# A change to a kernel

A Trainium2 kernel in raw Bass. Each change is traced through the code before it is run; then its result is given, and at the end why.

## The inputs

From the reference program:

~~~python
D_MODEL = 1024
BATCH = 1
SEQ = 128
DEPTH = 1
DEC_BATCH = 1
DEC_SEQ = 1024
PAST_LEN = 256
GRID_W = 64
MIX_WIDTH = D_MODEL
HG_WIDTH = MIX_WIDTH // 2
HG_HEAD_DIM = 128
HG_HEADS = HG_WIDTH // HG_HEAD_DIM
ATT_WIDTH = MIX_WIDTH - HG_WIDTH
HEAD_DIM = 64
N_HEADS = ATT_WIDTH // HEAD_DIM
N_KV_HEADS = 2
KV_WIDTH = N_KV_HEADS * HEAD_DIM
IN_WIDTH = 5 * HG_WIDTH + ATT_WIDTH + 2 * KV_WIDTH
D_FF = 128 * ((8 * D_MODEL // 3 + 127) // 128)
CHUNK = 16
Q_BLOCK = 128
ROPE_THETA = 10000.0
N_MOD = 9
ALPHA = (2.0 * DEPTH) ** 0.25
BETA = (8.0 * DEPTH) ** -0.25
LN_EPS = 1e-6
RMS_EPS = 1e-6
f32 = jnp.float32
kernel_name = "hymba_hgrn2_gqa_macaron_deepnorm_prefix_dit_step"
_drawn_inputs = setup_inputs
def setup_inputs(seed: int = 0) -> dict:
    key = jax.random.key(seed)
    ks = jax.random.split(key, 24)
    nrm = lambda k, shape, scale: scale * jax.random.normal(k, shape, f32)
    d = D_MODEL
    col_scale = jnp.ones((IN_WIDTH,), f32)
    col_scale = col_scale.at[HG_WIDTH:2 * HG_WIDTH].set(BETA).at[IN_WIDTH - KV_WIDTH:].set(BETA)
    return {
        "x_prompt": nrm(ks[0], (BATCH, SEQ, d), 1.0),
        "x_sample": nrm(ks[1], (DEC_BATCH, DEC_SEQ, d), 1.0),
        "cache_k": nrm(ks[2], (DEC_BATCH, DEPTH, PAST_LEN, N_KV_HEADS, HEAD_DIM), 1.0),
        "cache_v": nrm(ks[3], (DEC_BATCH, DEPTH, PAST_LEN, N_KV_HEADS, HEAD_DIM), 0.5),
        "state_hgrn_fwd": nrm(ks[4], (DEC_BATCH, DEPTH, HG_HEADS, HG_HEAD_DIM, HG_HEAD_DIM), 0.5),
        "state_hgrn_bwd": nrm(ks[5], (DEC_BATCH, DEPTH, HG_HEADS, HG_HEAD_DIM, HG_HEAD_DIM), 0.5),
        "c": nrm(ks[6], (DEC_BATCH, d), 1.0),
        "c_ctx": nrm(ks[7], (d,), 1.0),
        "w_mod": nrm(ks[8], (DEPTH, d, N_MOD * d), 0.5 * d ** -0.5),
        "b_mod": nrm(ks[9], (DEPTH, N_MOD * d), 0.02),
        "w_ffn1_in": nrm(ks[10], (DEPTH, d, 2 * D_FF), BETA * d ** -0.5),
        "w_ffn1_out": nrm(ks[11], (DEPTH, D_FF, d), BETA * D_FF ** -0.5),
        "w_ffn2_in": nrm(ks[12], (DEPTH, d, 2 * D_FF), BETA * d ** -0.5),
        "w_ffn2_out": nrm(ks[13], (DEPTH, D_FF, d), BETA * D_FF ** -0.5),
        "w_in": nrm(ks[14], (DEPTH, d, IN_WIDTH), d ** -0.5) * col_scale,
        "w_out": nrm(ks[15], (DEPTH, MIX_WIDTH, d), BETA * MIX_WIDTH ** -0.5),
        "q_norm_g": 1.0 + nrm(ks[16], (DEPTH, HEAD_DIM), 0.05),
        "k_norm_g": 1.0 + nrm(ks[17], (DEPTH, HEAD_DIM), 0.05),
        "hg_norm_g": 1.0 + nrm(ks[18], (DEPTH, HG_WIDTH), 0.05),
        "lb_logits_fwd": nrm(ks[19], (DEPTH + 1, HG_WIDTH), 0.5),
        "lb_logits_bwd": nrm(ks[20], (DEPTH + 1, HG_WIDTH), 0.5),
        "ln_g": 1.0 + nrm(ks[21], (DEPTH, 3, d), 0.05),
        "ln_b": nrm(ks[22], (DEPTH, 3, d), 0.02),
    }
def setup_inputs(seed=0):
    import zlib
    import numpy as np
    out = dict(_drawn_inputs(seed))
    spreads = {}
    factors = {'cache_k': 8.0,
     'cache_v': 8.0,
     'state_hgrn_fwd': 8.0,
     'state_hgrn_bwd': 8.0,
     'w_ffn1_in': 3.286,
     'w_ffn1_out': 3.288,
     'w_ffn2_in': 3.384,
     'w_ffn2_out': 3.376,
     'q_norm_g': 8.0,
     'hg_norm_g': 8.0}
    for name, (base, spread) in spreads.items():
        noise = np.random.default_rng([zlib.crc32(name.encode()), seed]).standard_normal(out[name].shape)
        drawn = base * np.exp(spread * noise) if base else spread * noise
        out[name] = __import__('jax').numpy.asarray(drawn.astype(out[name].dtype))
    for name, factor in factors.items():
        out[name] = (out[name] * factor).astype(out[name].dtype)
    return out
~~~

## The kernel

This version passes the check below. Parts that the changes do not touch are left out, as marked.

~~~python
from contextlib import ExitStack
import numpy as np
import concourse.bass as bass
from concourse import mybir
ALU = mybir.AluOpType
ACT = mybir.ActivationFunctionType
F32 = mybir.dt.float32
F16 = mybir.dt.float16
F32R = mybir.dt.float32r
I32 = mybir.dt.int32
AX_X = mybir.AxisListType.X
P = 128
D = 1024
KT = D // P
N_LAT, N_CTX = 1024, 128
TOK = N_LAT + N_CTX
NT = TOK // P
CTX_T = N_LAT // P
CH = 384
NCH = TOK // CH
TPC = CH // P
FF = 2816
NB = FF // P
GB = 2
NG = NB // GB
HGW = 512
HGH = 4
NH, NKV, DH = 8, 2, 64
# ... lines 29 to 31 left out
GRID_W = 64
N_MOD = 9
ALPHA = 2.0 ** 0.25
EPS = 1e-6
# ... lines 36 to 38 left out
SCAN = 32
# ... lines 40 to 47 left out
    def __init__(self, nc, base):
        self.nc, self.at = nc, base
# ... lines 50 to 55 left out
class Chain:
    def __init__(self, eng, sem):
        self.eng, self.sem, self.n = eng, sem, 0
    def __call__(self, ins):
        self.n += 1
        ins.then_inc(self.sem, 1)
        self.eng.wait_ge(self.sem, self.n)
class LoopChain(Chain):
    def begin(self, i, per, before=0):
# ... lines 65 to 71 left out
def power_of_two(nc, link, bound, q, s):
    link(nc.vector.tensor_scalar(q.bitcast(I32), bound.bitcast(I32), EXPONENT, None, ALU.bitwise_and))
    link(nc.vector.tensor_scalar(q, q, TINY, FULL, ALU.max, ALU.mult))
    link(nc.vector.reciprocal(s, q))
def spread_max(nc, K, out, column):
    return nc.tensor.matmul(out, column.broadcast_to([P, P]), K.ident[:], start=True, stop=True)
def largest(nc, out, x):
    return nc.vector.tensor_reduce(out, x, AX_X, ALU.max, apply_absolute_value=True)
class Feed:
    def __init__(self, K, ctx, nc, tag, src, tmp, banks, scale_i, shift_i, chunks=((0, 3), (3, 6), (6, 9))):
        self.K, self.nc, self.src, self.tmp, self.banks = K, nc, src, tmp, banks
        self.scale_i, self.shift_i, self.chunks = scale_i, shift_i, chunks
        sem = lambda n: K.semaphore(f"{tag}_{n}")
        self.turned, self.affine, self.hi, self.lo = sem("turned"), sem("affine"), sem("feed_hi"), sem("feed_lo")
# ... lines 86 to 99 left out
        K, nc, nb = self.K, self.nc, len(self.banks)
# ... lines 101 to 114 left out
    def scale(self, act, chunks=None):
# ... lines 116 to 118 left out
        K, nc = self.K, self.nc
# ... lines 120 to 127 left out
class Norm:
    def __init__(self, K, ctx, nc, tag, place, ln_i, gate_i, res_src, out_dst, gB, bB, xo, before=None):
        self.K, self.nc, self.ln_i, self.gate_i = K, nc, ln_i, gate_i
        self.res_src, self.out_dst, self.gB, self.bB, self.xo = res_src, out_dst, gB, bB, xo
        sem = lambda n: K.semaphore(f"{tag}_{n}")
        self.gate = place(f"{tag}_gate_rows", [P, 2, D])
        self.xs = place(f"{tag}_residual", [P, D])
        self.before = before
        if before is not None:
            self.gR, self.bR = place(f"{tag}_residual_ln_g", [P, D]), place(f"{tag}_residual_ln_b", [P, D])
        self.st = place(f"{tag}_stats", [P, 2, 6])
        self.mv = place(f"{tag}_meanvar", [P, NT, 2])
        self.rs = place(f"{tag}_rstd", [P, NT])
        self.half = place(f"{tag}_minus_half", [P, 1])
        self.gates, self.rows = sem("gate_rows_loaded"), sem("ln_rows_loaded")
        self.res, self.res_used = sem("residual_loaded"), sem("residual_used")
        self.chain, self.bn, self.rstd, self.z = sem("norm_chain"), sem("bn_done"), sem("rstd_done"), sem("z_done")
        self.pool_chain, self.xo_done, self.stored = sem("pool_chain"), sem("xo_done"), sem("x_stored")
    def load(self, sp, affine_free):
        K = self.K
# ... lines 148 to 165 left out
    def start(self, dve):
        self.link = Chain(dve, self.chain)
        if self.before is not None:
            dve.wait_ge(self.gates, 64)
            for rows in (self.gR, self.bR):
                self.link(self.nc.vector.tensor_scalar(rows[:], rows[:], ALPHA, None, ALU.mult))
    def sums(self, dve, t, Y, src=None, freed=None, inv=None):
# ... lines 173 to 198 left out
    def unit(self, dve, t, Y):
        dve.wait_ge(self.bn, t + 1)
        dve.wait_ge(self.rstd, t + 1)
        nc = self.nc
        nc.vector.tensor_scalar(Y[:, t, :], Y[:, t, :], self.mv[:, t, 0:1], self.rs[:, t:t + 1],
                                ALU.subtract, ALU.mult).then_inc(self.z, 1)
        if t == 0:
            dve.wait_ge(self.rows, 32)
        else:
            dve.wait_ge(self.stored, 16 * t)
        dve.wait_ge(self.z, t + 1)
        self.link(nc.vector.tensor_tensor(self.xo, Y[:, t, :], self.gB, ALU.mult))
        nc.vector.tensor_tensor(self.xo, self.xo, self.bB, ALU.add).then_inc(self.xo_done, 1)
    def pool(self, gp):
        nc = self.nc
        link = Chain(gp, self.pool_chain)
        link(nc.gpsimd.memset(self.half[:], -0.5))
        def rstd(t):
            gp.wait_ge(self.bn, t + 1)
            link(nc.gpsimd.tensor_scalar(self.rs[:, t:t + 1], self.mv[:, t, 1:2], EPS, None, ALU.add))
            nc.gpsimd.tensor_tensor(self.rs[:, t:t + 1], self.rs[:, t:t + 1], self.half[:], ALU.pow).then_inc(self.rstd, 1)
        for t in range(NT):
            rstd(t)
class Modulation:
    ROWS = (2, 5, 8)
    ORDER = (2, 3, 4, 6, 7, 5, 8)
    STEPS = 2 * KT
    picks = 10
    def __init__(self, K, nc, place, banks):
        self.K, self.nc = K, nc
        sem = lambda n: K.semaphore(f"mod_{n}")
# ... lines 230 to 232 left out
        self.row = place("gate_row", [4, 512])
# ... lines 234 to 246 left out
        self.w_used, self.chain, self.mod_ok, self.x_in = (sem(n) for n in ("w_used", "chain", "mod_ok", "x_in"))
# ... lines 248 to 250 left out
        self.summed, self.row_copied, self.row_out, self.late_read, self.late_ok = (
            sem(n) for n in ("summed", "row_copied", "rows_stored", "late_columns_read", "late_scaled"))
        self.w_mod = K.w_mod[0].rearrange("(k p) n -> p k n", p=P)
    def load_parameters(self, sp):
        K, rows1, rows2 = self.K, self.rows1, self.rows2
# ... lines 256 to 293 left out
        nc, K = self.nc, self.K
        link = Chain(gp, self.picked)
# ... lines 296 to 305 left out
        nc, K = self.nc, self.K
# ... lines 307 to 326 left out
    def sum_up(self, pe, n):
# ... lines 328 to 330 left out
        if m in self.ROWS:
            half = int(m == 5)
# ... lines 333 to 335 left out
        else:
            at = 16 * (3, 4, 6, 7).index(m)
# ... lines 338 to 347 left out
        K = self.K
# ... lines 349 to 356 left out
    def group(self, i):
        return self.K.mod[:, i * KT:(i + 1) * KT, :]
# ... lines 359 to 361 left out
        nc, K = self.nc, self.K
        self.link = link = Chain(dve, self.chain)
# ... lines 364 to 372 left out
        nc, K, link, bounds = self.nc, self.K, self.link, self.bounds
# ... lines 374 to 385 left out
    def step(self, dve, n):
# ... lines 387 to 389 left out
        load = 4 * g + k // 2
# ... lines 391 to 408 left out
        nc, K, M, link, bounds, ncol = self.nc, self.K, self.K.mod, self.link, self.bounds, self.ncol
# ... lines 410 to 435 left out
        nc, K, link, bounds = self.nc, self.K, self.link, self.bounds
# ... lines 437 to 443 left out
class Projections:
    CHUNKS = ((0, 1), (1, 3), (3, 6), (6, 9))
    W, NP, NH10 = 256, 3, NH + NKV
    def __init__(self, K, nc, place, banks, ring_at, odd_at, out_at):
        self.K, self.nc = K, nc
        W, NP, NH10 = self.W, self.NP, self.NH10
        sem = lambda n: K.semaphore(f"qkv_{n}")
# ... lines 451 to 455 left out
        self.part = [fixed(f"ffn1_gated_{i}", [P, D], out_at + 4096 * i) for i in range(2)]
# ... lines 457 to 460 left out
        self.gate = place("ffn1_gate_rows", [P, 2, D])
        self.rmax, self.wmax, self.wq, self.ws, self.winv = (
            place(f"qkv_w_{n}", [P, NP]) for n in ("row_max", "max", "unit", "scale", "inverse"))
        self.st, self.mv, self.rs = place("ffn1_stats", [P, 2, 6]), place("ffn1_meanvar", [P, NT, 2]), place("ffn1_rstd", [P, NT])
        self.ss, self.half = place("qkv_square_sums", [P, NT, NH10]), place("minus_half", [P, NH10])
# ... lines 466 to 468 left out
        self.raw_in, self.w_max, self.w_spread, self.w_scale, self.w_hi, self.w_lo = (
            sem(n) for n in ("w_loaded", "w_max", "w_max_spread", "w_scaled", "w_hi", "w_lo"))
        self.gates, self.res, self.res_used = sem("gates_loaded"), [sem("residual_even"), sem("residual_odd")], sem("residual_used")
        self.chain, self.bn, self.rstd, self.z, self.stored = (
            sem(n) for n in ("chain", "bn_done", "norm_rstd", "z_done", "z_stored"))
        self.acc, self.left, self.consts, self.squared, self.summed, self.qk_rstd, self.roped, self.pchain, self.cached = (
            sem(n) for n in ("accumulated", "left_psum", "consts", "squared", "summed", "rstd", "roped", "pool_chain", "cache_stored"))
# ... lines 476 to 493 left out
    def store(self, sp, old_h_read):
        K = self.K
# ... lines 496 to 513 left out
        nc, K, feed, W = self.nc, self.K, self.feed, self.W
# ... lines 515 to 572 left out
        nc, K, W, feed = self.nc, self.K, self.W, self.feed
# ... lines 574 to 616 left out
        nc, link = self.nc, self.link
# ... lines 618 to 626 left out
    def start(self, dve):
        self.link = Chain(dve, self.chain)
    def bracket(self, dve, t):
        nc, Y = self.nc, self.K.Y
        if t == 0:
            dve.wait_ge(self.gates, 32)
        dve.wait_ge(self.res[t % 2], 16 * (t // 2 + 1))
        self.link(nc.vector.tensor_tensor(Y[:, t, :], Y[:, t, :], self.gate[:, int(t == CTX_T), :], ALU.mult))
        nc.vector.scalar_tensor_tensor(Y[:, t, :], self.xs[t % 2][:], ALPHA, Y[:, t, :], ALU.mult, ALU.add).then_inc(self.res_used, 1)
    def vector(self, dve, py, hq, y_ready, y_added, done):
        nc, K, Y, feed, link, NH10 = self.nc, self.K, self.K.Y, self.feed, self.link, self.NH10
        def gated(t):
            part, v = self.part[t % 2], int(t == CTX_T)
            for half in range(2):
                m, cols = 2 * t + half, slice(half * 512, (half + 1) * 512)
# ... lines 642 to 652 left out
        def unit(t):
            dve.wait_ge(self.bn, t + 1)
            dve.wait_ge(self.rstd, t + 1)
            nc.vector.tensor_scalar(Y[:, t, :], Y[:, t, :], self.mv[:, t, 0:1], self.rs[:, t:t + 1],
                                    ALU.subtract, ALU.mult).then_inc(self.z, 1)
# ... lines 658 to 660 left out
        def turned(t):
# ... lines 662 to 669 left out
            A, B = self.ra[:].rearrange("p (h d) -> p h d", d=DH), self.rb[:].rearrange("p (h c s e) -> p h c s e", h=NH10, c=2, s=2)
# ... lines 671 to 731 left out
    def pool(self, gp):
        nc = self.nc
        link = Chain(gp, self.pchain)
        link(nc.gpsimd.memset(self.half[:], -0.5))
        def norm_root(t):
            gp.wait_ge(self.bn, t + 1)
            link(nc.gpsimd.tensor_scalar(self.rs[:, t:t + 1], self.mv[:, t, 1:2], EPS, None, ALU.add))
            nc.gpsimd.tensor_tensor(self.rs[:, t:t + 1], self.rs[:, t:t + 1], self.half[:, 0:1], ALU.pow).then_inc(self.rstd, 1)
        def qk_root(t):
            gp.wait_ge(self.summed, t + 1)
            link(nc.gpsimd.tensor_scalar(self.ss[:, t, :], self.ss[:, t, :], 1.0 / DH, EPS, ALU.mult, ALU.add))
            nc.gpsimd.tensor_tensor(self.ss[:, t, :], self.ss[:, t, :], self.half[:], ALU.pow).then_inc(self.qk_rstd, 1)
        for t in range(5):
            norm_root(t)
        qk_root(0)
        norm_root(5)
        qk_root(1)
        norm_root(6)
        norm_root(7)
# ... lines 751 to 769 stand in the diff
        sa = [place(f"{tag}_silu_{i}", [P, CH]) for i in range(2)]
        rmax, wmax, wq, ws, winv = (place(f"{tag}_win_{n}", [P, 2]) for n in ("row_max", "max", "unit", "scale", "inverse"))
        omax, oq, os_ = (place(f"{tag}_wout_{n}", [P, GB]) for n in ("max", "unit", "scale"))
        hmax = place(f"{tag}_h_max", [P, GB, NCH])
# ... lines 774 to 786 stand in the diff
        w_max, w_spread, w_scale, in_hi, in_lo = (sem(n) for n in ("win_max", "win_max_spread", "win_scaled", "win_hi", "win_lo"))
        out_in = [sem("wout_loaded_even"), sem("wout_loaded_odd")]
        o_scale, out_hi, out_lo = sem("wout_scaled"), sem("wout_hi"), sem("wout_lo")
        au, silu, hprod, h_hi, h_lo = sem("au_ready"), sem("silu_done"), sem("h_done"), sem("h_hi"), sem("h_lo")
        h_max, h_spread, h_scale = sem("h_max"), sem("h_max_spread"), sem("h_scaled")
        y_ready, y_added, chain = sem("y_ready"), sem("y_added"), sem("chain")
# ... lines 793 to 795 left out
        UPG = GB * NCH
        HPG = 2 * NT
        @block.sync
        def _(sp):
            def load_in(blk, par):
                for s in range(2):
                    sp.dma_start(wraw[par][:, s], wi_v[:, s, :, bass.ds(blk * P, P)]).then_inc(raw_in[par], 16)
            def load_out(blk, par):
                sp.dma_start(oraw[par][:], wo_v[:, bass.ds(blk, 1), :]).then_inc(out_in[par], 16)
            def group(i):
                sp.wait_ge(in_lo, i * GB + 2)
                load_in(i * GB + 3, 1)
                sp.wait_ge(in_lo, i * GB + 3)
                load_in(i * GB + 4, 0)
                sp.wait_ge(out_lo, i * GB + GB)
                for b in range(GB):
                    load_out(i * GB + (GB + b), b)
# ... lines 813 to 816 left out
            def first_group(i):
                done = Modulation.STEPS * (i - 1)
# ... lines 819 to 835 left out
                sp.wait_ge(out_lo, i * GB + GB)
# ... lines 837 to 850 left out
            sp.wait_ge(in_lo, 1)
            load_in(2, 0)
            if mod:
                mod.load_base(sp, 0)
                mod.loaded = 0
                late(0)
                for i in range(NG - 2):
# ... lines 858 to 863 stand in the diff
            load_in(NB - 1, 1)
            sp.wait_ge(out_lo, NB - GB)
            for b in range(GB):
                load_out(NB - GB + b, b)
            if mod:
                sp.wait_ge(mod.row_out, 96)
                qkv.load_gates(sp)
# ... lines 871 to 886 stand in the diff
                        if piece is not None and k % 2 == 0:
                            piece(half * KT // 2 + k // 2)
                        for w, a in PASSES:
                            last = nc.tensor.matmul(bank[:, 0:CH], win[b][w][:, half, k, :],
                                                    K.A[a][:, k, c * CH:(c + 1) * CH],
                                                    start=(n == 0), stop=(n == 3 * KT - 1))
                            n += 1
                last.then_inc(au, 1)
            def spread_win(blk, par):
# ... lines 896 to 904 stand in the diff
                for t in range(NT):
                    down_tile(i, t, bank_free)
            def down_tile(i, t, bank_free=None):
                pe.wait_ge(h_lo, i * UPG + GB * (t // TPC + 1))
                for half in range(2):
# ... lines 910 to 912 left out
                    pe.wait_ge(y_added, i * HPG + m + 1)
                    n = 0
                    for b in range(GB):
                        for a, w in PASSES:
                            last = nc.tensor.matmul(py[m % 3], h[a][:, b, t * P:(t + 1) * P],
                                                    wout[w][:, b, half * 512:(half + 1) * 512],
# ... lines 919 to 940 stand in the diff
            def opening_group():
                for k in range(KT):
                    mod.feed.turn_piece(pe, 0, k)
                for c in range(NCH):
                    pe.wait_ge(mod.feed.lo, KT * (c + 1))
# ... lines 946 to 948 left out
                pe.wait_ge(w_scale, 2)
# ... lines 950 to 952 left out
            def first_group(i):
# ... lines 954 to 965 left out
                if 2 <= i <= 8:
                    if mod.ORDER[i - 2] in mod.ROWS:
                        row = mod.ROWS.index(mod.ORDER[i - 2])
                        bank_free = lambda: pe.wait_ge(mod.row_copied, row + 1)
                        pe.wait_ge(y_added, (i - 1) * HPG + 3)
# ... lines 971 to 975 left out
                if i == 9:
                    pe.wait_ge(y_added, (i - 1) * HPG + 3)
                    qkv.spread(pe)
                    bank_free = lambda: pe.wait_ge(qkv.w_scale, 1)
# ... lines 980 to 982 left out
            if mod:
                mod.first_products(pe, spread_first)
                mod.first_spread(pe)
                opening_group()
                for i in range(1, NG):
                    first_group(i)
            else:
                spread_first()
# ... lines 991 to 1003 stand in the diff
                act.wait_ge(w_scale, blk + 1)
                nc.scalar.activation(win[par][0][:], wraw[par][:], ACT.Copy, scale=ws[:, par:par + 1]).then_inc(in_hi, 1)
            def wout_hi(i):
                act.wait_ge(o_scale, i + 1)
                for b in range(GB):
                    nc.scalar.activation(wout[0][:, b, :], oraw[b][:], ACT.Copy, scale=os_[:, b:b + 1]).then_inc(out_hi, 1)
            def hidden_hi(i, par):
                act.wait_ge(h_scale, i + 1)
                for c in range(NCH):
# ... lines 1013 to 1021 stand in the diff
            def group(i, par, first=False, last=False, row=None, weights=False):
                gate(i, 0, 0)
                if not first:
                    hidden_hi(i - 1, 1 - par)
                win_hi(i * GB + 1, 1)
# ... lines 1027 to 1029 left out
                    mod.copy_row(act, row)
                if weights:
                    qkv.weights_hi(act)
                if not last:
                    win_hi(i * GB + 2, 0)
                gate(i, 1, 0)
# ... lines 1036 to 1041 stand in the diff
                mod.feed.scale(act, (2,))
                win_hi(1, 1)
                gate(0, 0, 1)
                gate(0, 0, 2)
                win_hi(2, 0)
                gate(0, 1, 0)
# ... lines 1048 to 1050 left out
            if mod:
# ... lines 1052 to 1055 left out
                for i in range(1, NG):
                    m = mod.ORDER[i - 2] if 2 <= i <= 8 else None
                    group(i, i % 2, last=i == NG - 1, row=mod.ROWS.index(m) if m in mod.ROWS else None, weights=i == 9)
            else:
                win_hi(0, 0)
                group(0, 0, first=True)
                group(1, 1)
# ... lines 1063 to 1071 stand in the diff
            dve.sem_inc(hprod, 2)
            dve.sem_inc(y_added, 3)
            link = LoopChain(dve, chain)
            def win_max(blk, par, n):
                dve.wait_ge(raw_in[par], n * 32 + 32)
                largest(nc, rmax[:, par:par + 1], wraw[par][:].rearrange("p s k n -> p (s k n)")).then_inc(w_max, 1)
# ... lines 1078 to 1081 left out
            def win_scale(blk, par):
                win_power(blk, par)
                nc.vector.tensor_tensor(winv[:, par:par + 1], wq[:, par:par + 1], K.unit_a[:, unit_i:unit_i + 1],
                                        ALU.mult).then_inc(w_scale, 1)
                dve.wait_ge(w_scale, blk + 1)
            def win_lo(blk, par):
                dve.wait_ge(in_hi, blk + 1)
                nc.vector.scalar_tensor_tensor(win[par][1][:], wraw[par][:], ws[:, par:par + 1], win[par][0][:],
                                               ALU.mult, ALU.subtract).then_inc(in_lo, 1)
            def wout_scale(i):
                for b in range(GB):
                    dve.wait_ge(out_in[b], i * 16 + 16)
                    link(largest(nc, omax[:, b:b + 1], oraw[b][:]))
                link(nc.vector.tensor_scalar(oq[:].bitcast(I32), omax[:].bitcast(I32), EXPONENT, None, ALU.bitwise_and))
                link(nc.vector.tensor_scalar(oq[:], oq[:], TINY, FULL, ALU.max, ALU.mult))
                nc.vector.reciprocal(os_[:], oq[:]).then_inc(o_scale, 1)
            def wout_lo(i):
                dve.wait_ge(o_scale, i + 1)
                for b in range(GB):
# ... lines 1101 to 1109 stand in the diff
                                               ALU.mult, ALU.mult).then_inc(hprod, 1)
                dve.wait_ge(hprod, u + 3)
                link(largest(nc, hmax[:, b, c:c + 1], dst))
            def hidden_max(i):
                link(nc.vector.tensor_reduce(hrow[:], hmax[:], AX_X, ALU.max))
                link(nc.vector.tensor_tensor(hrow[:], hrow[:], oq[:], ALU.mult))
                nc.vector.tensor_reduce(htop[:], hrow[:], AX_X, ALU.max).then_inc(h_max, 1)
            def hidden_scale(i, last=False):
                dve.wait_ge(h_spread, i + 1)
                if not last:
                    dve.wait_ge(w_spread, i * GB + (GB + 2))
                link(nc.vector.tensor_reduce(hall[:], h_all, AX_X, ALU.max))
                power_of_two(nc, link, hall[:], hq[:], hs[:])
                nc.vector.tensor_scalar(hfac[:], oq[:], hs[:], None, ALU.mult).then_inc(h_scale, 1)
                dve.wait_ge(h_scale, i + 1)
            def hidden_lo(i, par):
                for c in range(NCH):
                    for b in range(GB):
                        at = slice(c * CH, (c + 1) * CH)
                        dve.wait_ge(h_hi, i * UPG + (c * GB + b + 1))
                        nc.vector.scalar_tensor_tensor(h[1][:, b, at], hf[par][:, b, at], hfac[:, b:b + 1], h[0][:, b, at],
                                                       ALU.mult, ALU.subtract).then_inc(h_lo, 1)
            def add(i, t, fresh=False):
                for half in range(2):
                    m = 2 * t + half
                    dst = Y[:, t, half * 512:(half + 1) * 512]
                    dve.wait_ge(y_ready, i * HPG + m + 1)
                    if fresh:
                        ins = nc.vector.tensor_scalar(dst, py[m % 3], hq[:], None, ALU.mult)
                    else:
                        ins = nc.vector.scalar_tensor_tensor(dst, py[m % 3], hq[:], dst, ALU.mult, ALU.add)
                    ins.then_inc(y_added, 1)
# ... lines 1142 to 1144 left out
            def group(i, par, n, first=False, fresh=False, last=False, at=None, late=None, brackets=False):
# ... lines 1146 to 1191 left out
                if brackets:
                    dve.wait_ge(y_added, i * HPG + 3)
# ... lines 1194 to 1197 left out
                    win_max(i * GB + 3, 1, n + 1)
                if more:
                    steps(at + 11, at + 13)
                if brackets:
                    qkv.bracket(dve, 6)
# ... lines 1203 to 1208 stand in the diff
                win_max(0, 0, 0)
                win_power(0, 0)
                dve.sem_inc(w_scale, 1)
                win_lo(0, 0)
                mod.first_columns(dve)
# ... lines 1214 to 1239 left out
            else:
# ... lines 1241 to 1250 left out
                with dve.Fori(2, NG - 1, 2) as i:
                    link.begin(i, per, link.at - per)
                    group(i, 0, i)
                    link.end()
                    link.begin(i + 1, per, link.at - per)
# ... lines 1256 to 1282 stand in the diff
        sem = lambda n: K.semaphore(f"att_{n}")
        NKT = 2 + NT
        LATK = 2 + CTX_T
        SC = DH ** -0.5
        NPT = 6
        NU = NT * NKV
# ... lines 1289 to 1304 left out
        cache_in, q_twice, v_hi, v_lo, turned, hi, lo, rows = (
# ... lines 1306 to 1317 left out
        first = [sum(tiles[:u]) for u in range(NU + 1)]
# ... lines 1319 to 1332 left out
        def _(sp):
# ... lines 1334 to 1339 left out
        def _(pe):
# ... lines 1341 to 1467 left out
        def _(act):
# ... lines 1469 to 1487 left out
            def exponents(u, s):
# ... lines 1489 to 1493 left out
                nc.scalar.activation(pr[u % 2][s][:, 0:tiles[u] * P], score_view(u, s), ACT.Exp, bias=low[:, u % 2, s:s + 1],
                                     scale=-1.0, accum_out=rsum[:, u % 2, s:s + 1]).then_inc(ex, 1)
# ... lines 1496 to 1543 left out
        def _(dve):
# ... lines 1545 to 1628 left out
        def _(gp):
# ... lines 1630 to 1652 left out
def hgrn_phase(nc, K, place, banks):
    with ExitStack() as ctx:
        sem = lambda n: K.semaphore(f"scan_{n}")
# ... lines 1656 to 1664 left out
        B = [[place(f"scan_buf_{d}_{i}", [P, TOK]) for i in range(4)] for d in range(2)]
        nb = place("scan_norm", [P, TOK])
        S = place("states", [P, NSC, P])
# ... lines 1668 to 1681 left out
        (logf, sums, sums_e, dev, e_dev, factors) = (
            sem(n) for n in ("logf", "sums", "sums_exp", "deviation", "deviation_exp", "factors"))
# ... lines 1684 to 1686 left out
        stored, chain, pchain = sem("states_stored"), sem("chain"), sem("pool_chain")
        first_max, w_turned = K.wide[3][:, 0:5 * P], sem("first_w_max_spread")
        w_max, w_stored, w_spread, w_scale = sem("w_max"), sem("w_max_stored"), sem("w_max_loaded"), sem("w_scaled")
# ... lines 1690 to 1724 left out
        def _(sp):
# ... lines 1726 to 1732 left out
            def load(n, b):
                sp.wait_ge(w_lo, split_at[n - 1, b] + 1)
                sp.dma_start(raw[:, b], wv[:, :, COLS[b] + n * P:COLS[b] + (n + 1) * P]).then_inc(raw_in, 16)
            def spread_max(n, late):
                done = 2 * (n - 1) + late
                a, b = (4, 5) if late else (0, 4)
                sp.wait_ge(w_max, done + 1)
                if done:
                    sp.wait_ge(w_spread, 16 * done)
                flat = K.spread[a:b, :].rearrange("j p -> (j p)")
                sp.dma_start(flat.rearrange("(p j) -> p j", j=b - a), rmax[:, a:b]).then_inc(w_stored, 16)
                sp.wait_ge(w_stored, 16 * (done + 1))
                sp.dma_start(spread[:, a * P:b * P], flat.unsqueeze(0).broadcast_to([P, (b - a) * P])).then_inc(w_spread, 16)
# ... lines 1746 to 1769 left out
        def _(gp):
# ... lines 1771 to 1788 left out
            for h in range(HGH):
# ... lines 1790 to 1792 left out
                for t0, t1 in ((0, 4), (4, NT)):
                    for c in range(CPT):
                        rows = slice(c * SCAN, (c + 1) * SCAN)
# ... lines 1796 to 1798 left out
        def _(pe):
# ... lines 1800 to 1839 left out
            def weights(h, d, r):
                _, Bq, Bi, Bd = B[d]
# ... lines 1842 to 1856 left out
            def outputs(h, d, r):
                _, Bq, Bi, Bd = B[d]
# ... lines 1859 to 1991 left out
            def root(h):
                if h < 0:
                    return
                act.wait_ge(left, ring_at[h, "norm", NCH - 1] + 4)
                nc.scalar.activation(nb[:], nb[:], ACT.Exp, scale=-0.5).then_inc(rs_s, 1)
# ... lines 1997 to 2222 left out
def mix_out_phase(nc, K, place, banks):
    with ExitStack() as ctx:
        sem = lambda n: K.semaphore(f"mixout_{n}")
        Y = K.Y
# ... lines 2227 to 2229 left out
        otop, oall, oq, os_ = (place(f"mixout_o_{n}", [P, 1]) for n in ("top", "all_max", "unit", "scale"))
        tmp = [place(f"mixout_tmp_{i}", [P, CH]) for i in range(2)]
        gB, bB, xo = (place(f"mixout_{n}", [P, D]) for n in ("ln_g_rows", "ln_b_rows", "x_row"))
        norm = Norm(K, ctx, nc, "mixout", place, 1, 5, K.x1_rows, K.x2_rows, gB[:], bB[:], xo[:], before=0)
        feed = Feed(K, ctx, nc, "mixout", Y, tmp, banks[0:4], 7, 6)
        py = K.wide[2:4]
        raw_in = sem("w_loaded")
        o_max, o_spread, o_scale, w_scale, chain = (
            sem(n) for n in ("o_max", "o_max_spread", "o_scaled", "w_scaled", "chain"))
        w_hi, w_lo, o_hi, o_lo, y_ready, y_taken = (sem(n) for n in ("w_hi", "w_lo", "o_hi", "o_lo", "y_ready", "y_taken"))
# ... lines 2240 to 2316 left out
    half = DH // 2
    inv = 10000.0 ** (-np.arange(0, half, 2, dtype=np.float32) / half)
    n = np.arange(N_LAT)
    row = (n // GRID_W).astype(np.float32)[:, None] * inv
# ... lines 2321 to 2326 left out
    def semaphore(self, name):
        self.held.append(self.nc.alloc_semaphore(name))
        return self.held[-1]
# ... lines 2330 to 2334 left out
    K.nc, K.held = nc, []
    place = Plan(nc, (nc.sbuf_base + 63) // 64 * 64)
    K.ident = place("ident", [P, P])
    K.mod = place("mod_cols", [P, 72, 2])
    K.cols = place("param_cols", [P, C_END])
    K.lbd = place("lb_logit_difference", [P, 2, HGH])
    K.unit_a = place("act_units", [P, 8])
    K.A = [place("act_hi", [P, KT, TOK], F16), place("act_lo", [P, KT, TOK], F16)]
    K.o_at = place.at
# ... lines 2344 to 2403 left out
~~~

## The check

Each version is built for the chip and then run in the instruction-level simulator with its race detector on. The run must end, and the outputs must be finite and agree with the reference within bounds. A version can fail by a data race, a semaphore race, a deadlock, NaN or inf, wrong values, a read of memory that it has not written, or a refusal by the build. The simulator fills memory that was never written with NaN and refuses most reads of bytes that still belong to an earlier tile. The race detector takes semaphore waits and drains, with what follows from them, as order. Queue order serves between TensorE's matmuls and transposes, except in the row-tile case below; on another engine it does not order a compute instruction's write after an earlier compute instruction's read, whatever the distance. It also counts as data races, when nothing orders them, two engines on one PSUM bank and 32-partition quadrant, reads included; two matmuls from different row tiles of one tiling mode into one bank and quadrant; and two Pool instructions in which different Q7 cores both read or both write the same 16 partitions, the cores being counted from each operand's start partition. A wait on an engine's compute instruction covers its earlier compute instructions. Most reads of SBUF or PSUM bytes last written under another tensor's name are refused, padding included.

## Change 1, to the kernel above

~~~diff
--- before.py
+++ after.py
@@ -751,19 +751,100 @@
         norm_root(8)
         for t in range(2, NT):
             qk_root(t)
+class Ending:
+    def __init__(self, K, nc, tag, place, ln_i, gate_i, res_src, out_dst):
+        self.K, self.nc, self.ln_i, self.gate_i, self.res_src, self.out_dst = K, nc, ln_i, gate_i, res_src, out_dst
+        sem = lambda n: K.semaphore(f"{tag}_{n}")
+        self.gate, self.res = place(f"{tag}_gate_rows", [P, 2, D]), place(f"{tag}_residual", [P, NT, D])
+        self.gB, self.bB = place(f"{tag}_ln_g_rows", [P, D]), place(f"{tag}_ln_b_rows", [P, D])
+        self.part = [place(f"{tag}_gated_{i}", [P, D]) for i in range(2)]
+        self.st, self.mv, self.rs = place(f"{tag}_stats", [P, 2, 6]), place(f"{tag}_meanvar", [P, NT, 2]), place(f"{tag}_rstd", [P, NT])
+        self.half = place(f"{tag}_minus_half", [P, 1])
+        self.top, self.all, self.q, self.s = (place(f"{tag}_chunk_{n}", [P, NCH]) for n in ("top", "all_max", "unit", "scale"))
+        self.fac, self.row = place(f"{tag}_chunk_factor", [P, NCH, GB]), place(f"{tag}_chunk_row_max", [P, GB])
+        self.rows, self.chain, self.pchain, self.bracketed = sem("rows_loaded"), sem("end_chain"), sem("end_pool_chain"), sem("bracketed")
+        self.summed, self.bn, self.rstd, self.centred, self.unit, self.row_done, self.last_done, self.stored = (
+            sem(n) for n in ("summed", "bn_done", "rstd_done", "centred", "unit_rows", "rows_done", "last_row_done", "rows_stored"))
+    def load(self, sp):
+        K = self.K
+        for v in range(2):
+            sp.dma_start(self.gate[:, v, :], K.mod_rows[v:v + 1, self.gate_i * D:(self.gate_i + 1) * D]
+                         .broadcast_to([P, D])).then_inc(self.rows, 16)
+        sp.dma_start(self.gB[:], K.ln_g[self.ln_i:self.ln_i + 1, :].broadcast_to([P, D])).then_inc(self.rows, 16)
+        sp.dma_start(self.bB[:], K.ln_b[self.ln_i:self.ln_i + 1, :].broadcast_to([P, D])).then_inc(self.rows, 16)
+        for t in range(NT):
+            sp.dma_start(self.res[:, t, :], self.res_src(t)).then_inc(self.rows, 16)
+    def store(self, sp):
+        for t in range(NT):
+            if t < NT - 1:
+                sp.wait_ge(self.row_done, t + 1)
+            else:
+                sp.wait_ge(self.last_done, 1)
+            sp.dma_start(self.out_dst(t), self.K.Y[:, t, :]).then_inc(self.stored, 16)
+        sp.wait_ge(self.stored, 16 * NT)
+    def pool(self, gp, y_added, summed_before):
+        nc, Y = self.nc, self.K.Y
+        link = Chain(gp, self.pchain)
+        link(nc.gpsimd.memset(self.half[:], -0.5))
+        gp.wait_ge(self.rows, 16 * (NT + 4))
+        for t in range(NT):
+            link(nc.gpsimd.tensor_scalar(self.res[:, t, :], self.res[:, t, :], ALPHA, None, ALU.mult))
+        def bracket(t):
+            gp.wait_ge(y_added, summed_before + 2 * t + 2)
+            link(nc.gpsimd.tensor_tensor(Y[:, t, :], Y[:, t, :], self.gate[:, int(t == CTX_T), :], ALU.mult))
+            nc.gpsimd.tensor_tensor(Y[:, t, :], Y[:, t, :], self.res[:, t, :], ALU.add).then_inc(self.bracketed, 1)
+        def root(t):
+            gp.wait_ge(self.bn, t + 1)
+            link(nc.gpsimd.tensor_scalar(self.rs[:, t:t + 1], self.mv[:, t, 1:2], EPS, None, ALU.add))
+            nc.gpsimd.tensor_tensor(self.rs[:, t:t + 1], self.rs[:, t:t + 1], self.half[:], ALU.pow).then_inc(self.rstd, 1)
+        def shift(t):
+            gp.wait_ge(self.unit, t + 1)
+            nc.gpsimd.tensor_tensor(Y[:, t, :], Y[:, t, :], self.bB[:], ALU.add).then_inc(self.row_done, 1)
+        for t in range(NT):
+            bracket(t)
+        for t in range(NT):
+            root(t)
+            if t:
+                shift(t - 1)
+    def start(self, dve):
+        self.link = Chain(dve, self.chain)
+        dve.wait_ge(self.rows, 16 * (NT + 4))
+    def tile(self, dve, t, py, y_ready, y_added, done):
+        nc, Y, link, part, c = self.nc, self.K.Y, self.link, self.part[t % 2], t // TPC
+        for half in range(2):
+            m, cols = 2 * t + half, slice(half * 512, (half + 1) * 512)
+            dve.wait_ge(y_ready, done + m + 1)
+            nc.vector.scalar_tensor_tensor(part[:, cols], py[m % 3], self.q[:, c:c + 1], self.gate[:, int(t == CTX_T), cols],
+                                           ALU.mult, ALU.mult).then_inc(y_added, 1)
+        dve.wait_ge(y_added, done + 2 * t + 5)
+        dve.wait_ge(self.bracketed, t + 1)
+        nc.vector.tensor_tensor(Y[:, t, :], Y[:, t, :], part[:], ALU.add).then_inc(self.summed, 1)
+        dve.wait_ge(self.summed, t + 1)
+        if t:
+            dve.wait_ge(self.bn, t)
+        for h in range(2):
+            link(nc.vector.bn_stats(self.st[:, h, :], Y[:, t, h * 512:(h + 1) * 512]))
+        nc.vector.bn_aggr(self.mv[:, t, :], self.st[:]).then_inc(self.bn, 1)
+        dve.wait_ge(self.bn, t + 1)
+        nc.vector.scalar_tensor_tensor(Y[:, t, :], Y[:, t, :], self.mv[:, t, 0:1], self.gB[:], ALU.subtract, ALU.mult).then_inc(self.centred, 1)
+    def unit_rows(self, act, t):
+        act.wait_ge(self.centred, t + 1)
+        act.wait_ge(self.rstd, t + 1)
+        self.nc.scalar.activation(self.K.Y[:, t, :], self.K.Y[:, t, :], ACT.Copy, scale=self.rs[:, t:t + 1]).then_inc(self.unit, 1)
+    def last_row(self, dve):
+        t, Y = NT - 1, self.K.Y
+        dve.wait_ge(self.centred, NT)
+        dve.wait_ge(self.rstd, NT)
+        self.nc.vector.scalar_tensor_tensor(Y[:, t, :], Y[:, t, :], self.rs[:, t:t + 1], self.bB[:], ALU.mult, ALU.add).then_inc(self.last_done, 1)
 def ffn_phase(nc, K, place, banks, tag, w_in, w_out, res_src, out_dst, gate_i, ln_i, unit_i, first=False):
     with ExitStack() as ctx:
         sem = lambda n: K.semaphore(f"{tag}_{n}")
         Y = K.Y
         win = [[place(f"{tag}_win_{s}_{x}", [P, 2, KT, P], F16) for x in ("hi", "lo")] for s in range(2)]
-        raw_at = place.at
         wraw = [place(f"{tag}_win_raw_{s}", [P, 2, KT, P]) for s in range(2)]
-        gB = nc.alloc_sbuf_tensor_at(f"{tag}_ln_g_rows", [P, D], F32, offset=raw_at)
-        bB = nc.alloc_sbuf_tensor_at(f"{tag}_ln_b_rows", [P, D], F32, offset=raw_at + 4 * D)
         wout = [place(f"{tag}_wout_{x}", [P, GB, D], F16) for x in ("hi", "lo")]
         out_at = place.at
         oraw = [place(f"{tag}_wout_raw_{s}", [P, D]) for s in range(GB)]
-        xo = nc.alloc_sbuf_tensor_at(f"{tag}_x_row", [P, D], F32, offset=out_at)
         hf = [place(f"{tag}_h_{x}", [P, GB, TOK]) for x in ("even", "odd")]
         odd_at = place.at - 4 * GB * TOK
         h = [place(f"{tag}_h_{x}", [P, GB, TOK], F16) for x in ("hi", "lo")]
@@ -774,13 +855,13 @@
         hrow = place(f"{tag}_h_row_max", [P, GB])
         htop, hall, hq, hs = (place(f"{tag}_h_{n}", [P, 1]) for n in ("top", "all_max", "unit", "scale"))
         hfac = place(f"{tag}_h_factor", [P, GB])
-        mod = qkv = norm = None
+        mod = qkv = end = None
         if first:
             mod = Modulation(K, nc, place, banks)
             place.at = max(place.at, mod.ring_at + 49152)
             qkv = Projections(K, nc, place, banks, mod.ring_at, odd_at, out_at)
         else:
-            norm = Norm(K, ctx, nc, tag, place, ln_i, gate_i, res_src, out_dst, gB[:], bB[:], xo[:])
+            end = Ending(K, nc, tag, place, ln_i, gate_i, res_src, out_dst)
         pa, pu, py = banks[0:2], banks[2:4], banks[4:7]
         h_all, w_all = banks[7][:, 0:P], [banks[7][:, P:2 * P], banks[7][:, 2 * P:3 * P]]
         raw_in = [sem("win_loaded_even"), sem("win_loaded_odd")]
@@ -858,6 +939,7 @@
                     first_group(i)
             else:
                 group(0)
+                end.load(sp)
                 with sp.Fori(1, NG - 2, 1) as i:
                     group(i)
             sp.wait_ge(in_lo, NB - 2)
@@ -871,16 +953,16 @@
                 qkv.load_residuals(sp)
                 qkv.store(sp, lambda: sp.wait_ge(h_lo, (NG - 1) * UPG))
             else:
-                norm.load(sp, lambda: sp.wait_ge(in_lo, NB))
+                end.store(sp)
         @block.tensor
         def _(pe):
-            def up(i, b, c, piece=None):
+            def up(i, b, c, piece=None, n=None):
                 blk = i * GB + b
-                u = i * UPG + (b * NCH + c)
+                s = (b * NCH + c if n is None else n) % 2
+                u = i * UPG + (b * NCH + c if n is None else n)
                 if c == 0:
                     pe.wait_ge(in_lo, blk + 1)
                 pe.wait_ge(hprod, u + 1)
-                s = (b * NCH + c) % 2
                 for half, bank in ((0, pa[s]), (1, pu[s])):
                     n = 0
                     for k in range(KT):
@@ -896,9 +978,9 @@
                 pe.wait_ge(w_max, blk + 1)
                 pe.wait_ge(w_scale, blk)
                 spread_max(nc, K, w_all[par], rmax[:, par:par + 1]).then_inc(w_spread, 1)
-            def spread_h(i, last=False):
+            def spread_h(i):
                 pe.wait_ge(h_max, i + 1)
-                pe.wait_ge(w_scale, i * GB + (GB if last else GB + 1))
+                pe.wait_ge(w_scale, min(i * GB + GB + 1, NB) if mod else i * GB + (GB + 1))
                 spread_max(nc, K, h_all, htop[:]).then_inc(h_spread, 1)
             def down(i, bank_free=None):
                 pe.wait_ge(out_lo, i * GB + GB)
@@ -919,22 +1001,46 @@
                                                     start=(n == 0), stop=(n == 3 * GB - 1))
                             n += 1
                     last.then_inc(y_ready, 1)
-            def group(i, first=False, last=False):
+            def group(i, first=False):
                 up(i, 0, 0)
                 if not first:
                     spread_h(i - 1)
                 spread_win(i * GB + 1, 1)
                 up(i, 0, 1)
                 up(i, 0, 2)
-                if not last:
-                    if not first:
-                        pe.wait_ge(h_scale, i)
-                    pe.wait_ge(w_scale, i * GB + 2)
-                    spread_win(i * GB + 2, 0)
+                if not first:
+                    pe.wait_ge(h_scale, i)
+                pe.wait_ge(w_scale, i * GB + 2)
+                spread_win(i * GB + 2, 0)
                 if not first:
                     down(i - 1)
                 for c in range(NCH):
                     up(i, 1, c)
+            def spread_chunk(c):
+                pe.wait_ge(h_max, NG + c)
+                pe.wait_ge(h_scale, NG - 1 + c)
+                pe.wait_ge(w_scale, NB)
+                spread_max(nc, K, h_all, end.top[:, c:c + 1]).then_inc(h_spread, 1)
+            def last_group(i):
+                up(i, 0, 0, n=0)
+                spread_h(i - 1)
+                spread_win(i * GB + 1, 1)
+                up(i, 0, 1, n=1)
+                down(i - 1)
+                up(i, 1, 0, n=2)
+                up(i, 1, 1, lambda k: spread_chunk(0) if k == 4 else None, n=3)
+                pe.wait_ge(out_lo, NB)
+                for t in (0, 1):
+                    down_tile(i, t)
+                spread_chunk(1)
+                down_tile(i, 2)
+                up(i, 0, 2, n=4)
+                down_tile(i, 3)
+                up(i, 1, 2, n=5)
+                down_tile(i, 4)
+                spread_chunk(2)
+                for t in (5, 6, 7, 8):
+                    down_tile(i, t)
             def spread_first():
                 pe.wait_ge(w_max, 1)
                 spread_max(nc, K, w_all[0], rmax[:, 0:1]).then_inc(w_spread, 1)
@@ -991,13 +1097,11 @@
                 group(0, first=True)
                 with pe.Fori(1, NG - 1, 1) as i:
                     group(i)
-                group(NG - 1, last=True)
-            spread_h(NG - 1, last=True)
+                last_group(NG - 1)
             if mod:
+                spread_h(NG - 1)
                 pe.wait_ge(out_lo, NB)
                 qkv.tensor(pe, lambda t: down_tile(NG - 1, t))
-            else:
-                down(NG - 1)
         @block.scalar
         def _(act):
             def win_hi(blk, par):
@@ -1013,9 +1117,9 @@
                     for b in range(GB):
                         nc.scalar.activation(h[0][:, b, c * CH:(c + 1) * CH], hf[par][:, b, c * CH:(c + 1) * CH], ACT.Copy,
                                              scale=hfac[:, b:b + 1]).then_inc(h_hi, 1)
-            def gate(i, b, c):
-                u = i * UPG + (b * NCH + c)
-                s = (b * NCH + c) % 2
+            def gate(i, b, c, n=None):
+                s = (b * NCH + c if n is None else n) % 2
+                u = i * UPG + (b * NCH + c if n is None else n)
                 act.wait_ge(au, u + 1)
                 act.wait_ge(hprod, u + 1)
                 nc.scalar.activation(sa[s][:], pa[s][:, 0:CH], ACT.Silu, scale=winv[:, b:b + 1]).then_inc(silu, 1)
@@ -1036,6 +1140,29 @@
                 wout_hi(i)
                 gate(i, 1, 1)
                 gate(i, 1, 2)
+            def chunk_hi(c):
+                act.wait_ge(h_scale, NG + c)
+                for b in range(GB):
+                    nc.scalar.activation(h[0][:, b, c * CH:(c + 1) * CH], hf[0][:, b, c * CH:(c + 1) * CH], ACT.Copy,
+                                         scale=end.fac[:, c, b:b + 1]).then_inc(h_hi, 1)
+            def last_group(i):
+                gate(i, 0, 0, n=0)
+                hidden_hi(i - 1, 1)
+                win_hi(i * GB + 1, 1)
+                gate(i, 0, 1, n=1)
+                wout_hi(i)
+                gate(i, 1, 0, n=2)
+                chunk_hi(0)
+                gate(i, 1, 1, n=3)
+                chunk_hi(1)
+                end.unit_rows(act, 0)
+                gate(i, 0, 2, n=4)
+                end.unit_rows(act, 1)
+                end.unit_rows(act, 2)
+                gate(i, 1, 2, n=5)
+                chunk_hi(2)
+                for t in range(3, NT - 1):
+                    end.unit_rows(act, t)
             def opening_group():
                 mod.feed.scale(act, (0, 1))
                 gate(0, 0, 0)
@@ -1063,9 +1190,9 @@
                 with act.Fori(2, NG - 1, 2) as i:
                     group(i, 0)
                     group(i + 1, 1)
-                group(NG - 1, 0, last=True)
-            hidden_hi(NG - 1, 0)
+                last_group(NG - 1)
             if mod:
+                hidden_hi(NG - 1, 0)
                 qkv.scalar(act)
         @block.vector
         def _(dve):
@@ -1101,9 +1228,9 @@
                     dve.wait_ge(out_hi, i * GB + (b + 1))
                     nc.vector.scalar_tensor_tensor(wout[1][:, b, :], oraw[b][:], os_[:, b:b + 1], wout[0][:, b, :],
                                                    ALU.mult, ALU.subtract).then_inc(out_lo, 1)
-            def product(i, par, b, c):
-                u = i * UPG + (b * NCH + c)
-                s = (b * NCH + c) % 2
+            def product(i, par, b, c, n=None):
+                s = (b * NCH + c if n is None else n) % 2
+                u = i * UPG + (b * NCH + c if n is None else n)
                 dst = hf[par][:, b, c * CH:(c + 1) * CH]
                 dve.wait_ge(silu, u + 1)
                 nc.vector.scalar_tensor_tensor(dst, pu[s][:, 0:CH], winv[:, b:b + 1], sa[s][:],
@@ -1203,6 +1330,56 @@
                     qkv.bracket(dve, 7)
                 product(i, par, 1, 2)
                 hidden_max(i)
+            def chunk_max(c):
+                link(nc.vector.tensor_tensor(end.row[:], hmax[:, :, c], oq[:], ALU.mult))
+                nc.vector.tensor_reduce(end.top[:, c:c + 1], end.row[:], AX_X, ALU.max).then_inc(h_max, 1)
+                dve.wait_ge(h_max, NG + c)
+            def chunk_scale(c):
+                dve.wait_ge(h_spread, NG + c)
+                link(nc.vector.tensor_reduce(end.all[:, c:c + 1], h_all, AX_X, ALU.max))
+                power_of_two(nc, link, end.all[:, c:c + 1], end.q[:, c:c + 1], end.s[:, c:c + 1])
+                nc.vector.tensor_scalar(end.fac[:, c, :], oq[:], end.s[:, c:c + 1], None, ALU.mult).then_inc(h_scale, 1)
+                dve.wait_ge(h_scale, NG + c)
+            def chunk_lo(i, c):
+                for b in range(GB):
+                    at = slice(c * CH, (c + 1) * CH)
+                    dve.wait_ge(h_hi, i * UPG + (c * GB + b + 1))
+                    nc.vector.scalar_tensor_tensor(h[1][:, b, at], hf[0][:, b, at], end.fac[:, c, b:b + 1], h[0][:, b, at],
+                                                   ALU.mult, ALU.subtract).then_inc(h_lo, 1)
+            def last_group(i):
+                tile = lambda t: end.tile(dve, t, py, y_ready, y_added, i * HPG)
+                dve.wait_ge(h_lo, i * UPG - UPG)
+                product(i, 0, 0, 0, n=0)
+                hidden_scale(i - 1)
+                win_scale(i * GB + 1, 1)
+                hidden_lo(i - 1, 1)
+                win_lo(i * GB + 1, 1)
+                product(i, 0, 0, 1, n=1)
+                for t in range(NT):
+                    add(i - 1, t)
+                wout_scale(i)
+                product(i, 0, 1, 0, n=2)
+                chunk_max(0)
+                wout_lo(i)
+                chunk_scale(0)
+                chunk_lo(i, 0)
+                product(i, 0, 1, 1, n=3)
+                chunk_max(1)
+                end.start(dve)
+                tile(0)
+                chunk_scale(1)
+                chunk_lo(i, 1)
+                tile(1)
+                tile(2)
+                product(i, 0, 0, 2, n=4)
+                tile(3)
+                product(i, 0, 1, 2, n=5)
+                chunk_max(2)
+                chunk_scale(2)
+                chunk_lo(i, 2)
+                for t in range(4, NT):
+                    tile(t)
+                end.last_row(dve)
             def opening_group():
                 mod.columns(dve)
                 mod.x_max(dve)
@@ -1256,27 +1433,18 @@
                     group(i + 1, 1, i + 1)
                     link.end()
                 link.begin(NG - 1, per, link.at - per)
-                group(NG - 1, 0, NG - 1, last=True)
-            hidden_scale(NG - 1, last=True)
-            hidden_lo(NG - 1, 0)
+                last_group(NG - 1)
             if mod:
+                hidden_scale(NG - 1, last=True)
+                hidden_lo(NG - 1, 0)
                 qkv.vector(dve, py, hq[:], y_ready, y_added, (NG - 1) * HPG)
-            else:
-                norm.start(dve)
-                for t in range(NT + 1):
-                    if t < NT:
-                        add(NG - 1, t)
-                        dve.wait_ge(y_added, (NG - 1) * HPG + 2 * t + 5)
-                        norm.sums(dve, t, Y)
-                    if t >= 1:
-                        norm.unit(dve, t - 1, Y)
         @block.gpsimd
         def _(gp):
             if mod:
                 mod.constants(gp)
                 qkv.pool(gp)
             else:
-                norm.pool(gp)
+                end.pool(gp, y_added, 3 + (NG - 2) * HPG)
 def attention_phase(nc, K, place, banks):
     HPK = NH // NKV
     with ExitStack() as ctx:
~~~

### Trace

1. Hunks in order.
- New class `Ending`: 13 row DMAs on `rows`, Pool brackets, roots and shifts, DVE `tile`, ACT `unit_rows`, DVE `last_row`. It places gate, residual, ln rows, two parts and small tiles.
- `ffn_phase` drops `raw_at`, the overlaid `gB`/`bB` and `xo`; `Norm` becomes `Ending` when `first` is false.
- SP: `end.load` after `group(0)`; `end.store` at the end.
- PE: `up` gains `n`; `spread_h` loses `last`; new `spread_chunk` and `last_group`.
- ACT: `gate` gains `n`; new `chunk_hi` and `last_group`.
- DVE: `product` gains `n`; new `chunk_max`, `chunk_scale`, `chunk_lo`, `last_group`.
- Pool: `end.pool(gp, y_added, 3 + (NG - 2) * HPG)`.

2. Constants: NG=11, NB=22, UPG=6, HPG=18. The last group is i=10, blocks 20 and 21, par 0.

3. Space. Large tiles in bytes: A 36864, Y 36864, win 16384, wraw 16384, wout 8192, oraw 8192, hf 18432, h 9216, sa 3072, ident and mod 1088. Their sum is 154688. `Ending` adds 8192 + 36864 + 8192 + 8192 = 61440, giving 216128 plus small tiles. The Trainium skill's usable figure of about 208 KiB is 212992. Is that the binding limit here? The passing first phase appears to take 154688 + ring 49152 + gate 8192 = 212032, plus `gate_row` 2048 unless the ring covers it, plus parameter columns and smalls. That makes about 214000, so the passing kernel seems to exceed 212992 already. The issuing queues in the printed code are SP only, and the active size is 229376. The placement of Y and the limit of `Plan` are left out, so this stays a risk and not a finding.

4. Unit numbering. PE, ACT and DVE all visit n=0..5 as (0,0),(0,1),(1,0),(1,1),(0,2),(1,2). `pe.wait_ge(hprod, u + 1)` at n=4 (u=64) needs 65, which is 2 + 63 products, so n=2 has left banks s=0. `product` waits `silu`, which waits `au`, so the ACT read is covered too. `winv[:, b:b+1]` and `win[b]` still hold blocks 20 and 21, since no later block is split. The wait on `in_lo` falls at c==0 of each block, before c=2 of that block.

5. Bank 7. `spread_h(9)` waits `w_scale` 21, and `spread_win(21, 1)` waits `w_max` 22, supplied by group 9's `win_max(i * GB + 3, 1, n + 1)`. DVE reads `h_all` only after `w_spread` 22, so no write overlaps it. `spread_chunk(0)` waits `h_max` 11, `h_scale` 10, `w_scale` 22: both earlier readers are finished. Chunk 1 waits `h_scale` 11 and chunk 2 waits 12, each raised after the previous `h_all` read. `h_spread` stands at 10 before, so `NG + c` matches 11, 12, 13.

6. The piece inside `up(i, 1, 1)`: `piece(half * KT // 2 + k // 2)` gives 0..7, so k==4 occurs once, at half 1. It writes bank 7 while a group is open in `pu[1]`, bank 3. By the PSUM page `first_mm` clears only its own bank, so the sum survives. For mod, `min(i * GB + GB + 1, NB)` gives 22 at i=10, the former value.

7. Walk for a deadlock.
- DVE does product 0, scales, `hidden_lo`, `win_lo`, product 1, adds for group 9, `wout_scale`. PE runs up 0, spreads, up 1, down(9), so the adds get `y_ready`. ACT's `wout_hi` sits after gate 1 and needs `o_scale` 11, which comes before product 2.
- `chunk_scale(0)` needs PE inside up 3, which needs only product 1 and `h_max` 11. ACT `chunk_hi(0)` follows, then gate 3.
- PE tiles 0 and 1: y_added is 183 after the adds; m=3 needs 184, tile(0)'s first half. Tile(0) runs before `chunk_scale(1)`, so PE reaches `spread_chunk(1)`.
- Tile 2 (m=5) needs 186, tile(1)'s first half, issued after `chunk_lo(1)`. ACT does `chunk_hi(1)` before `unit_rows(0)`, so this clears.
- Up 4 precedes product 4; down tile 3 (m=7) needs 188, tile(2)'s first half. Up 5 follows. Down tile 4 (m=9) needs 190, tile(3)'s first half, before product 5 on DVE.
- ACT gate 5 waits for unit rows 1 and 2, whose tiles came before product 4. Tile 5 (m=11) needs 192, tile(4)'s first half, after chunk 2. No cycle appears.

8. Does new h data overwrite what down(9) still reads? `chunk_hi(0)` waits `h_scale` 11, raised after all group 9 adds, which waited for `y_ready` 180. `chunk_lo` is later on the same chain. `h_lo` reaches 62, 64, 66, matching `GB * (t // TPC + 1)`. `wout_hi(10)` is gated likewise through `o_scale`. `hf[0]` was last read by group 8's split, closed by `h_lo` 54.

9. Pool brackets: y_added at 3 + 162 + 2t + 2 means exactly that add(9, t) is complete; t=8 gives 183. Multiply is linked before add, and DVE waits `bracketed` t+1 before touching Y[t]. Later tile increments only exceed the thresholds.

10. `tile`: part[t%2] is reused after `summed` for t-2 was waited on. The read of part waits 180 + 2t + 5, which is 3 + 180 + 2(t+1). `st`, `mv` and the centred step are each separated by `link` or `bn`. `q[:, c]` is complete since `chunk_scale` waits `h_scale`. Only `py` is a PSUM input.

11. Finishing rows: ACT waits `centred` and `rstd`; Pool `shift` waits `unit`; eight shifts cover t 0..7. ACT covers 0,1,2 and 3..7, eight increments. Row 8 goes through `last_row`, which waits both semaphores at 9, and SP waits `last_done`. Pool roots for t follow its brackets and do not need shift(t). `stored` 144 ends the phase.

12. Loads: 2 + 2 + 9 DMAs give 208 = 16 * (NT + 4), waited on by Pool and, in `start`, by DVE. ACT reads none of these buffers. `half` and `res` are linked on Pool.

13. Arithmetic: (sum of groups 0..9)*gate + ALPHA*res + (py*q)*gate equals the old bracket; `Norm.sums` is left out, but `Projections.bracket` has this form. `fac = oq * s` pairs with wout scaled by 1/oq. Centring times g, then rstd, then b is the same norm.

14. Chain: `last_group` links only after `link.begin(NG - 1, ...)` and no `end` depends on its count. Names `ln_g_rows` and `ln_b_rows` are now created once. The strided `hmax[:, :, c]` is [P, 2], same as `oq`.

15. Weighing: no ordering fault was found. The riskiest access is the chunk spread into bank 7 beside DVE's reads, closed by `pe.wait_ge(h_scale, NG - 1 + c)`. The remaining doubt is space, whose total rests on unseen placements. The forecast is that the version passes.

Verdict before the run: it passes the check (chance of passing: 80 in 100).

### Result

The version passed the check. It also gave the right result on a Trainium2 chip.

## Why change 1 passed

A near version failed with a data race:

~~~text
PsumBankConflict: PSUM bank conflict (core 0): DVE READ(psum) and the earlier PE WRITE(psum) both use PSUM bank 7, partitions 0-31, and nothing orders them: the earlier instruction is PE instruction #13979 and engine DVE is only synchronized with PE instructions through #13978.
Prior Instruction I-20718 :  PE Matmult wait:S[ffn2_win_scaled]>=21 out=[dt.float32@psum_set+3840:[[4096, 128], [1, 128]]] in=[dt.float32@ident_49_set:[[128, 128], [1, 128]], dt.float32@ffn2_win_row_max_19692_set+1:[[2, 128], [0, 128]]] start_tensor_calc=True stop_tensor_calc=True tile_size=(128, 128) tile_position=(0, 0)  update:S[ffn2_win_max_spread]++1
[cut]
~~~

From that version to this one:

~~~diff
--- before.py
+++ after.py
@@ -764,6 +764,6 @@
         self.fac, self.row = place(f"{tag}_chunk_factor", [P, NCH, GB]), place(f"{tag}_chunk_row_max", [P, GB])
         self.rows, self.chain, self.pchain, self.bracketed = sem("rows_loaded"), sem("end_chain"), sem("end_pool_chain"), sem("bracketed")
-        self.summed, self.bn, self.rstd, self.centred, self.unit, self.row_done, self.stored = (
-            sem(n) for n in ("summed", "bn_done", "rstd_done", "centred", "unit_rows", "rows_done", "rows_stored"))
+        self.summed, self.bn, self.rstd, self.centred, self.unit, self.row_done, self.last_done, self.stored = (
+            sem(n) for n in ("summed", "bn_done", "rstd_done", "centred", "unit_rows", "rows_done", "last_row_done", "rows_stored"))
     def load(self, sp):
         K = self.K
@@ -777,5 +777,8 @@
     def store(self, sp):
         for t in range(NT):
-            sp.wait_ge(self.row_done, t + 1)
+            if t < NT - 1:
+                sp.wait_ge(self.row_done, t + 1)
+            else:
+                sp.wait_ge(self.last_done, 1)
             sp.dma_start(self.out_dst(t), self.K.Y[:, t, :]).then_inc(self.stored, 16)
         sp.wait_ge(self.stored, 16 * NT)
@@ -833,5 +836,5 @@
         dve.wait_ge(self.centred, NT)
         dve.wait_ge(self.rstd, NT)
-        self.nc.vector.scalar_tensor_tensor(Y[:, t, :], Y[:, t, :], self.rs[:, t:t + 1], self.bB[:], ALU.mult, ALU.add).then_inc(self.row_done, 1)
+        self.nc.vector.scalar_tensor_tensor(Y[:, t, :], Y[:, t, :], self.rs[:, t:t + 1], self.bB[:], ALU.mult, ALU.add).then_inc(self.last_done, 1)
 def ffn_phase(nc, K, place, banks, tag, w_in, w_out, res_src, out_dst, gate_i, ln_i, unit_i, first=False):
     with ExitStack() as ctx:
@@ -1348,5 +1351,5 @@
                 dve.wait_ge(h_lo, i * UPG - UPG)
                 product(i, 0, 0, 0, n=0)
-                hidden_scale(i - 1, last=True)
+                hidden_scale(i - 1)
                 win_scale(i * GB + 1, 1)
                 hidden_lo(i - 1, 1)
~~~

The easiest place to break is bank 7, which holds both `h_all` and `w_all`. In `last_group`, PE issues `spread_h(9)` and then `spread_win(21, 1)`. The second matmul writes `w_all[1]`, in other columns of the same bank, while DVE goes on to reduce `h_all`.

`hidden_scale(i - 1)` first waits `h_spread` at 10 and, since `last` is false, also `dve.wait_ge(w_spread, i * GB + (GB + 2))`, which is 22 for group 9. That wait covers the second matmul.

The near version called `hidden_scale(i - 1, last=True)`, which skips it. The message matches: the earlier write waits `ffn2_win_scaled` at 21 and raises `ffn2_win_max_spread`, so it is `spread_win(21, 1)`, #13979. DVE was ordered only through #13978, likely `spread_h(9)`. The DVE instruction is cut from the message; the `h_all` reduce is the likely one.

The deciding rule is in the check's text, the message and the PSUM page: two engines on one bank and quadrant collide even at different columns. Later reads are kept apart by `pe.wait_ge(h_scale, NG - 1 + c)`, since each new spread waits until the former `h_all` read is done.

The trace in hindsight. The forecast was right. Step 5 decided it: DVE reads `h_all` only after `w_spread` 22, the very wait the near version lacked, though its last step ranked the chunk spread as riskier. Recounted, one step is false in a detail. Step 6 says that the chunk spread is issued while a group is open in `pu[1]`. The piece number `half * KT // 2 + k // 2` is 4 at half 1 and array index k = 0, before that half's first matmul, so the group in `pa[1]` is closed and the one in `pu[1]` is not yet open. Its conclusion, that the sum survives, still holds. Step 3 left the space total open because the place of Y and the limit in `Plan` are left out; the build settles that it fits. Step 13 leaned on `Norm.sums`, left out, and on `Projections.bracket`; the right values settle it.

To carry over. When a loop's last trip is rewritten and a helper's `last` flag drops a wait, check whether the new trip still issues the matmul that wait covered, and compare by PSUM bank and quadrant, not by column.
